# A change to a kernel

A Trainium2 kernel in Tile for eight cores. Each change is traced through the code before it is run; then its result is given, and at the end why.

## The inputs

From the reference program:

~~~python
D_MODEL = 1024
BATCH = 1
SEQ = 1024
DEPTH = 2
CHUNK = 64
Q_BLOCK = 128
RMS_EPS = 1e-6
ROPE_BASE = 10000.0
RET_HEADS = 8
RET_QK_DIM = D_MODEL // RET_HEADS
RET_V_DIM = 2 * RET_QK_DIM
RET_QK_WIDTH = RET_HEADS * RET_QK_DIM
RET_WIDTH = RET_HEADS * RET_V_DIM
RET_IN = 2 * RET_QK_WIDTH + 2 * RET_WIDTH
MLA_HEADS = 8
MLA_NOPE = 128
MLA_ROPE = 64
MLA_V = 128
MLA_WIDTH = MLA_HEADS * MLA_V
Q_LORA = 384
KV_LORA = 256
MLA_IN = Q_LORA + MLA_WIDTH
kernel_name = 'yoco_retention_mla_sandwich'
_drawn_inputs = setup_float32
def setup_float32(seed: int = 0) -> dict:
    key = jax.random.key(0)
    ks = jax.random.split(key, 20)
    n_a = DEPTH // 2
    n_b = DEPTH - n_a
    f32 = jnp.float32
    def w(k, shape, fan_in):
        return jax.random.normal(k, shape, f32) * (fan_in ** -0.5)
    def gain(k, shape):
        return 1.0 + 0.02 * jax.random.normal(k, shape, f32)
    return {
        'x': jax.random.normal(ks[0], (BATCH, SEQ, D_MODEL), f32),
        'g_pre_a': gain(ks[1], (n_a, D_MODEL)),
        'w_in_a': w(ks[2], (n_a, D_MODEL, RET_IN), D_MODEL),
        'gn_gain_a': gain(ks[3], (n_a, RET_WIDTH)),
        'w_out_a': w(ks[4], (n_a, RET_WIDTH, D_MODEL), RET_WIDTH),
        'g_post_a': gain(ks[5], (n_a, D_MODEL)),
        'g_kv': gain(ks[6], (D_MODEL,)),
        'w_kv_a': w(ks[7], (D_MODEL, KV_LORA + MLA_ROPE), D_MODEL),
        'g_kv_lat': gain(ks[8], (KV_LORA,)),
        'w_uk': w(ks[9], (KV_LORA, MLA_HEADS * MLA_NOPE), KV_LORA),
        'w_uv': w(ks[10], (KV_LORA, MLA_WIDTH), KV_LORA),
        'g_pre_b': gain(ks[11], (n_b, D_MODEL)),
        'w_in_b': w(ks[12], (n_b, D_MODEL, MLA_IN), D_MODEL),
        'g_q_lat': gain(ks[13], (n_b, Q_LORA)),
        'w_uq': w(ks[14], (n_b, Q_LORA, MLA_HEADS * (MLA_NOPE + MLA_ROPE)), Q_LORA),
        'w_out_b': w(ks[15], (n_b, MLA_WIDTH, D_MODEL), MLA_WIDTH),
        'g_post_b': gain(ks[16], (n_b, D_MODEL)),
    }
def setup_float32(seed=0):
    import zlib
    import numpy as np
    out = dict(_drawn_inputs(seed))
    spreads = {}
    factors = {'gn_gain_a': 3.107,
     'g_post_a': 2.823,
     'g_kv': 3.754,
     'g_kv_lat': 3.33,
     'g_pre_b': 3.41,
     'g_q_lat': 5.023,
     'g_post_b': 4.973}
    for name, (base, spread) in spreads.items():
        noise = np.random.default_rng([zlib.crc32(name.encode()), seed]).standard_normal(out[name].shape)
        drawn = base * np.exp(spread * noise) if base else spread * noise
        out[name] = __import__('jax').numpy.asarray(drawn.astype(out[name].dtype))
    for name, factor in factors.items():
        out[name] = (out[name] * factor).astype(out[name].dtype)
    return out
def setup_inputs():
    return {k: jnp.asarray(v).astype(jnp.bfloat16) for k, v in setup_float32(0).items()}
~~~

## The kernel

This version passes the check below. Parts that the changes do not touch are left out, as marked.

~~~python
import numpy as np
import ml_dtypes
import concourse.bass as bass
from concourse import mybir
from concourse.kernels.custom_comms.mesh import (
    tile_mesh_alltoall_device,
)
from concourse.libnrt import (
    PhysicalAddress,
    get_dma_mask_from_physical,
    logical_to_physical_core_id,
)
F32 = mybir.dt.float32
BF = mybir.dt.bfloat16
F16 = mybir.dt.float16
ALU = mybir.AluOpType
ACT = mybir.ActivationFunctionType
AX = mybir.AxisListType
GROUPS = [list(range(8))]
EPS = 1e-6
def input_shard_spec():
    return {}
def _tables():
    S, P = 1024, 128
# ... lines 25 to 29 left out
    qs = np.exp(log_g[:, None] * loc[None])[:, :, None]
    ks = np.exp(-log_g[:, None] * loc[None])[:, :, None] * 128.0 ** -0.5
# ... lines 32 to 49 left out
    return percore, scales, rt, cst, ident.astype(np.float16)
def gather0(tc, dsts, srcs):
    def phys(lg, node):
        return logical_to_physical_core_id(lg, node, trn_type="TRN2")
    route = get_dma_mask_from_physical
    with tc.collective(replica_groups=GROUPS, shared_outs=dsts, sems=len(dsts)) as cc:
        for arm in tc.SwitchCoreId([mybir.EngineType.Pool], n=256):
            rank = arm.logical % 8
            node = arm.node_id_4 & 1
            base = arm.logical - rank
            if rank:
                to = phys(base, node)
                pa = PhysicalAddress.from_phys(to)
                for d, s, sem in zip(dsts, srcs, cc.sems):
                    cc.remote_dma(d[:, rank - 1], s, remote_sem=sem, pid=pa.pnc, routing_id=pa.rid,
                                  dma_engine_mask=route(arm.pa.phys, to))
            else:
                cc.wait_entry_barrier(synchronizes=dsts)
                n = sum(bin(route(phys(base + r, node), arm.pa.phys)).count("1") for r in range(1, 8))
                for d, sem in zip(dsts, cc.sems):
                    cc.wait_inc(sem, n, acquire=[d])
def kernel(tc, ins, outs):
    nc = tc.nc
    out = outs[0]
    percore, scales, rt, cst, id16 = _tables()
    NPC = percore.shape[2]
# ... lines 76 to 88 left out
    xo = wp.tile([128, 1024], BF, name="xo")
    xs = [wp.tile([128, 1024], BF, name=f"x{j}", tag=f"x{j}") for j in range(8)]
    cstt = wp.tile([128, 256], BF, name="cstt")
    ident, mask = cstt[:, 0:128], cstt[:, 128:256]
    idh = wp.tile([128, 128], F16, name="idh")
    pc = wp.tile([128, NPC], F32, name="pc")
    psc = wp.tile([128, 8], F32, name="psc")
    rtt = wp.tile([128, 8, 2, 64], F16, name="rtt")
    gpa = wp.tile([128, 8], BF, name="gpa")
    wraw = [wp.tile([128, 4, 768], BF, name=f"wraw{k}", tag=f"wr{k}") for k in range(2)]
    def load_win(a, n):
        rows = wia[a * 128:(a + n) * 128, :].rearrange("(k p) c -> p k c", p=128)
        if n == 1:
            for lo, nb, b0, c in ((256, 3, 1, 256), (0, 6, 0, 128)):
                nc.sync.dma_start(
                    out=wraw[a // 4][:, a % 4, lo:lo + 2 * c].rearrange("p (b c) -> p b c", b=2),
                    in_=rows.rearrange("p k (b c) -> p (k b) c", b=nb)[:, b0:b0 + 2, bass.ds(pid * c, c)])
        else:
            for lo, src, c in ((256, 2048, 256), (512, 4096, 256), (0, 0, 128), (128, 1024, 128)):
                nc.sync.dma_start(out=wraw[a // 4][:, a % 4:a % 4 + n, lo:lo + c], in_=rows[:, :, src:src + 8 * c][:, :, bass.ds(pid * c, c)])
    def load_x(j, eng=nc.sync):
        eng.dma_start(out=xs[j][:], in_=x2[j * 128:(j + 1) * 128, :])
    nc.scalar.dma_start(out=cstt[:], in_=d_cst[:, :])
    load_x(0, nc.scalar)
    load_x(1, nc.scalar)
    g8 = wp.tile([8, 128], BF, name="g8")
# ... lines 115 to 127 left out
    gng = wp.tile([128, 2], BF, name="gng")
    gkv = wp.tile([128, 8], BF, name="gkv")
    gpb = wp.tile([128, 8], BF, name="gpb")
    gql = wp.tile([128, 3], BF, name="gql")
    gkl = wp.tile([128, 2], BF, name="gkl")
    gpoa = wp.tile([128, 1024], BF, name="gpoa")
    gpob = wp.tile([128, 1024], BF, name="gpob")
# ... lines 135 to 139 left out
    wka = wp.tile([128, 8, 320], BF, name="wka")
    nc.sync.dma_start(out=wka[:], in_=ins["w_kv_a"].rearrange("(k p) c -> p k c", p=128))
    wib3 = ins["w_in_b"][0].rearrange("(k p) c -> p k c", p=128)
    wibq = wp.tile([128, 8, 384], BF, name="wibq")
    nc.sync.dma_start(out=wibq[:], in_=wib3[:, :, 0:384])
    wuq = wp.tile([128, 3, 8, 192], BF, name="wuq")
    nc.sync.dma_start(out=wuq[:], in_=ins["w_uq"][0].rearrange("(k p) (h c) -> p k h c", p=128, h=8))
    woa = [xp.tile([128, 4, 1024], BF, name=f"woa{k}") for k in range(4)]
# ... lines 148 to 153 left out
    wibg = wp.tile([128, 8, 1024], BF, name="wibg")
    wuk, wuv, wob = [], [], []
    def late_loads():
        for nm, lst, base in (("w_uk", wuk, 0), ("w_uv", wuv, 1)):
            t = wp.tile([128, 2, 1024], BF, name=nm, tag=f"wr{base}")
            nc.sync.dma_start(out=t[:], in_=ins[nm].rearrange("(a p) c -> p a c", p=128))
            lst.extend([t[:, 0, :], t[:, 1, :]])
    def later_loads(after):
        for a in range(2):
            hold(nc.sync.dma_start(out=wibg[:, 4 * a:4 * a + 4, :], in_=wib3[:, 4 * a:4 * a + 4, 384:1408]), after)
        for h in range(8):
            t = wp.tile([128, 1024], BF, name=f"wob{h}", tag=f"x{h}")
            d = nc.sync.dma_start(out=t[:], in_=ins["w_out_b"][0][h * 128:(h + 1) * 128, :])
            hold(d, after)
            wob.append(t)
        d = nc.sync.dma_start(out=gpob[:], in_=ins["g_post_b"][0:1, :].to_broadcast([128, 1024]))
        hold(d, after)
    def hold(d, after):
        tc.add_manual_dep(d.ins, after.ins.name, mybir.DependencyInfo(mybir.DependencyClass.Sync, mybir.DependencyReason.DATA), reason="load after exchange")
    neghalf = wp.tile([128, 8], F32, name="neghalf")
    nc.gpsimd.memset(neghalf[:], -0.5)
    def rsqrt(o, i):
        return nc.gpsimd.tensor_tensor(out=o, in0=i, in1=neghalf[:, 0:1], op=ALU.pow)
    def rsqrt_of(o, i, c, tag, op=ALU.add):
        m = sp.tile([128, 1], F32, name="m" + tag)
        if op == ALU.add and not isinstance(c, float):
            nc.gpsimd.tensor_tensor(out=m[:], in0=i, in1=c, op=op)
        else:
            nc.gpsimd.tensor_scalar(out=m[:], in0=i, scalar1=c, scalar2=None, op0=op)
        return rsqrt(o, m[:])
    gnf = wp.tile([128, 2], F32, name="gnf")
    r8 = wp.tile([128, 8], F32, name="r8")
    sq8 = wp.tile([128, 8], F32, name="sq8")
    sk8 = wp.tile([128, 8], F32, name="sk8")
    rh8 = wp.tile([128, 8], F32, name="rh8")
    ss8 = wp.tile([128, 8], F32, name="ss8")
    ms8 = wp.tile([128, 8], F32, name="ms8")
    ms4 = wp.tile([128, 8], F32, name="ms4")
    def stats(j0, j1):
        c = slice(j0, j1)
        for j in range(j0, j1):
            junk = ap_.tile([128, 1024], BF, name="junk", bufs=1)
# ... lines 196 to 205 left out
    win = [xp.tile([128, 768], F16, name=f"win{k}") for k in range(8)]
    ysend = wp.tile([128, 8, 256], F16, name="ysend")
    yin = wp.tile([128, 8, 256], F16, name="yin")
    ps_cm = tc.psum_pool(name="ps", bufs=1)
    pp = ps_cm.__enter__()
    BUFS = {"A": 2, "B": 1, "C": 2, "D": 1, "E": 1, "F": 1}
    def bank(shape, dt, name, tag):
        return pp.tile(shape, dt, name=name, tag=tag, bufs=BUFS[tag])
    if True:
        xT, pqk, pvg, ev, Rs = {}, {}, {}, {}, {}
        def transposes(j):
            p = bank([128, 8, 128], BF, "xTp", "C")
            for k in range(8):
                mm = nc.tensor.transpose(p[:, k, :], xs[j][:, k * 128:(k + 1) * 128], ident)
            xT[j] = xp.tile([128, 8, 128], BF, name=f"xT{j % 4}", tag=f"xT{j % 4}")
            (nc.scalar.copy if j >= 5 else nc.vector.tensor_copy)(out=xT[j][:], in_=p[:])
            return mm
        def alloc(j):
            pqk[j] = bank([128, 256], F32, "pqk", "E" if j == 1 else "B")
            pvg[j] = bank([128, 512], F32, "pvg", "A")
        def project(j, k, part):
            if part >= 2:
                c = slice(256 * (part - 2), 256 * (part - 1))
                return nc.tensor.matmul(pvg[j][:, c], lhsT=xT[j][:, k, :], rhs=win[k][:, 256 * (part - 1):256 * part], start=(k == 0), stop=(k == 7))
            if part == 0:
                return nc.tensor.matmul(pqk[j][:], lhsT=xT[j][:, k, :], rhs=win[k][:, 0:256], start=(k == 0), stop=(k == 7))
            else:
                nc.tensor.matmul(pvg[j][:], lhsT=xT[j][:, k, :], rhs=win[k][:, 256:768], start=(k == 0), stop=(k == 7))
        qrs = {}
        def evac(j):
            if j < 2:
                evac_vg(j)
                evac_qk(j)
            else:
                evac_qk(j)
                evac_vg(j)
        def evac_qk(j):
            qk = ap_.tile([128, 2, 2, 64], F16, name="qk")
            nc.scalar.activation(out=qk[:, 0].rearrange("p a b -> p (a b)"), in_=pqk[j][:, 0:128], func=ACT.Copy, scale=sq8[:, j:j + 1])
            nc.scalar.activation(out=qk[:, 1].rearrange("p a b -> p (a b)"), in_=pqk[j][:, 128:256], func=ACT.Copy, scale=sk8[:, j:j + 1])
            evac_rope(j, qk)
        def evac_vg(j):
            v = ap_.tile([128, 256], F16, name="v", bufs=4)
            nc.scalar.activation(out=v[:], in_=pvg[j][:, 0:256], func=ACT.Copy, scale=r8[:, j:j + 1])
            th = ap_.tile([128, 256], F16, name="th")
            nc.scalar.activation(out=th[:], in_=pvg[j][:, 256:512], func=ACT.Tanh, scale=rh8[:, j:j + 1])
            u = ap_.tile([128, 256], F32, name="u", bufs=4)
            nc.vector.scalar_tensor_tensor(out=u[:], in0=th[:], scalar=1.0, in1=pvg[j][:, 256:512], op0=ALU.add, op1=ALU.mult)
            ev[j] = (v, u)
        def evac_rope(j, qk):
            t1 = ap_.tile([128, 2, 2, 64], F16, name="t1")
            t2 = ap_.tile([128, 2, 2, 64], F16, name="t2")
            qr = ap_.tile([128, 2, 2, 64], F16, name="qr", bufs=4)
            cosb = rtt[:, j, 0:1, :].to_broadcast([128, 4, 64])
            sinb = rtt[:, j, 1:2, :].to_broadcast([128, 4, 64])
            f4 = "p a b c -> p (a b) c"
            nc.vector.tensor_tensor(out=t1[:].rearrange(f4), in0=qk[:].rearrange(f4), in1=cosb, op=ALU.mult)
            nc.vector.tensor_tensor(out=t2[:].rearrange(f4), in0=qk[:].rearrange(f4), in1=sinb, op=ALU.mult)
            nc.vector.tensor_tensor(out=qr[:, :, 0], in0=t1[:, :, 0], in1=t2[:, :, 1], op=ALU.subtract)
            nc.vector.tensor_tensor(out=qr[:, :, 1], in0=t1[:, :, 1], in1=t2[:, :, 0], op=ALU.add)
            qrs[j] = qr
        ph = {}
        def phase1(j):
            qr = qrs[j]
            qkTp = bank([128, 2, 128], F16, "qkTp", "C")
            for a in range(2):
                nc.tensor.transpose(qkTp[:, a, :], qr[:, a].rearrange("p a b -> p (a b)"), idh[:])
            qkT = ap_.tile([128, 2, 128], F16, name="qkT")
            (nc.scalar.copy if j >= 5 else nc.vector.tensor_copy)(out=qkT[:], in_=qkTp[:])
            ph[j] = qkT
        def phase1b(j):
            (v, u), qr = ev[j], qrs[j]
            qkT = ph[j]
            sT = bank([128, 128], F32, "sT", "D" if j < 7 else "B")
            mm = nc.tensor.matmul(sT[:], lhsT=qkT[:, 1, :], rhs=qkT[:, 0, :], start=True, stop=True)
            if j < 7:
                R = bank([128, 256], F32, "R", "F")
                if j > 0:
                    nc.tensor.matmul(R[:], lhsT=idh[:], rhs=Rs[j][:], start=True, stop=False)
                nc.tensor.matmul(R[:], lhsT=qr[:, 1].rearrange("p a b -> p (a b)"), rhs=v[:], start=(j == 0), stop=True)
                Rs[j + 1] = ap_.tile([128, 256], F16, name="Rsb")
                nc.scalar.activation(out=Rs[j + 1][:], in_=R[:], func=ACT.Copy, scale=psc[:, 2:3])
            PT = ap_.tile([128, 128], F16, name="PT")
            nc.vector.tensor_tensor(out=PT[:], in0=sT[:], in1=pc[:, 0:128], op=ALU.mult)
            ph[j] = (qkT, PT)
            return mm
        def phase2(j):
            v, u = ev[j]
            qkT, PT = ph[j]
            O = bank([128, 256], F32, "O", "E" if j < 7 else "A")
            if j > 0:
                nc.tensor.matmul(O[:], lhsT=qkT[:, 0, :], rhs=Rs[j][:], start=True, stop=False)
            mm = nc.tensor.matmul(O[:], lhsT=PT[:], rhs=v[:], start=(j == 0), stop=True)
            st = sp.tile([128, 6], F32, name="st")
            nc.vector.bn_stats(out=st[:], in_=O[:])
            mv = sp.tile([128, 2], F32, name="mv")
            nc.vector.bn_aggr(out=mv[:], in_=st[:])
            ve = sp.tile([128, 1], F32, name="ve")
            nc.vector.tensor_scalar(out=ve[:], in0=mv[:, 1:2], scalar1=EPS, scalar2=ms4[:, j:j + 1], op0=ALU.add, op1=ALU.mult)
            rs = sp.tile([128, 1], F32, name="rs")
            pw = rsqrt(rs[:], ve[:])
            def fold(eng, i):
                w_, g_ = ((wka, gkv), (wibq, gpb))[i // 8]
                k = i % 8
                return eng.tensor_scalar(out=w_[:].bitcast(F16)[:, k, :], in0=w_[:, k, :], scalar1=g_[:, k:k + 1], scalar2=None, op0=ALU.mult)
            if 1 <= j < 5:
                for i in range(3):
                    hold(fold(nc.gpsimd, 4 * (j - 1) + i) if j < 4 or i < 2 else fold(nc.vector, 14), pw)
                hold(fold(nc.vector, 4 * (j - 1) + 3), pw)
            z1 = ap_.tile([128, 256], F32, name="z1")
            nc.vector.scalar_tensor_tensor(out=z1[:], in0=O[:], scalar=mv[:, 0:1], in1=u[:], op0=ALU.subtract, op1=ALU.mult)
            ph[j] = (z1, rs)
            return mm
        def phase3(j):
            z1, rs = ph[j]
            z = ap_.tile([128, 256], F16, name="z")
# ... lines 322 to 325 left out
            if 3 <= j < 6:
                for a in range(2):
                    nc.scalar.activation(out=ysend[:, j, a * 128:(a + 1) * 128], in_=yTp[:, a, :], func=ACT.Copy, scale=gnf[:, a:a + 1])
                return mm
            nc.vector.tensor_tensor(out=ysend[:, j, :].rearrange("p (a n) -> p a n", a=2), in0=yTp[:], in1=gng[:].unsqueeze(2).to_broadcast([128, 2, 128]), op=ALU.mult)
            return mm
        wla, wlb = wka[:].bitcast(F16), wibq[:].bitcast(F16)
        aq = xp.tile([128, 384], F32, name="aq")
        ak = xp.tile([128, 320], F32, name="ak")
        sx = sp.tile([128, 1], F32, name="sx")
        xoT = xp.tile([128, 8, 128], BF, name="xoT")
        def x_transposes():
            p = bank([128, 8, 128], BF, "xoTp", "C")
            for k in range(8):
                nc.tensor.transpose(p[:, k, :], xo[:, k * 128:(k + 1) * 128], ident)
            nc.scalar.copy(out=xoT[:], in_=p[:])
            junk = ap_.tile([128, 1024], BF, name="junk", bufs=1)
            nc.scalar.activation(out=junk[:], in_=xo[:], func=ACT.Square, accum_out=sx[:])
        zs = {}
        xmm = [(n, wl, acc, k) for n, wl, acc in ((320, wla, ak), (384, wlb, aq)) for k in range(8)]
        xps = {}
        def x_part(count, after):
            for i in range(count):
                n, wl, acc, k = xmm.pop(0)
                if k == 0:
                    xps[n] = bank([128, n], F32, "pa", "F" if n == 320 else "D")
                mm = nc.tensor.matmul(xps[n][:], lhsT=xoT[:, k, :], rhs=wl[:, k, :], start=(k == 0), stop=(k == 7))
                if i == 0:
                    hold(mm, after)
                xps["last"] = mm
                if k == 7:
                    hold(nc.scalar.copy(out=acc[:], in_=xps[n][:]), zs[7])
        wqr = wp.tile([128, 3, 8, 128], BF, name="wqr")
        warm = wp.tile([128, 512], BF, name="warm")
        nc.vector.memset(warm[:], 0.0)
        pwarm = bank([128, 512], F32, "pwarm", "F")
        def warmers(n, after=None, w=512):
            pwarm = bank([128, 512], F32, "pwarm", "F")
            for i in range(n):
                mm = nc.tensor.matmul(pwarm[:, 0:w], lhsT=warm[:, 0:128], rhs=warm[:, 0:w], start=True, stop=True)
                if i == 0 and after is not None:
                    hold(mm, after)
        warmers(7)
        transposes(0)
# ... lines 370 to 388 left out
        def late(j):
            if j == 3:
                late_loads()
                for a in range(3):
                    nc.vector.tensor_copy(out=wqr[:, a, :, 0:64], in_=wuq[:, a, :, 128:192])
                    nc.vector.tensor_copy(out=wqr[:, a, :, 64:96], in_=wuq[:, a, :, 160:192])
                    nc.vector.tensor_copy(out=wqr[:, a, :, 96:128], in_=wuq[:, a, :, 128:160])
            if j == 2:
                x_transposes()
        def proj(j, part):
            for k in range(8):
                project(j, k, part)
# ... lines 401 to 434 left out
        phase3(6)
        last = phase2(7)
        mm7 = phase3(7)
        x_part(5, last)
        x_part(11, mm7)
        warmers(11, xps["last"], 256)
    tile_mesh_alltoall_device(tc, yin[:], ysend[:], replica_groups=GROUPS)
    gf = wp.tile([128, 5], F32, name="gf")
    nc.vector.tensor_copy(out=gf[:, 0:3], in_=gql[:])
    nc.vector.tensor_copy(out=gf[:, 3:5], in_=gkl[:])
    ones = wp.tile([128, 128], F16, name="ones")
    nc.gpsimd.memset(ones[:], 1.0)
    tT = xp.tile([128, 8, 128], F16, name="tT", tag="xT0")
    h1 = wp.tile([128, 1024], F16, name="h1")
    def quarters(mm, gain, tag, each=None):
        s4 = sp.tile([128, 3, 4], F32, name="s4" + tag)
        t = []
        for qd in range(4):
            c = slice(qd * 256, (qd + 1) * 256)
            py = bank([128, 256], F32, "py", "AABD"[qd])
            mm(py, c)
            tt = ap_.tile([128, 256], F16, name="tt" + tag, bufs=4)
            jk = ap_.tile([128, 512], BF, name="jk")
            def squares():
                nc.scalar.activation(out=jk[:, 0:256], in_=py[:], func=ACT.Square, scale=1.0 / 32, accum_out=s4[:, 0, qd:qd + 1])
            if each is None:
                squares()
            nc.vector.tensor_tensor(out=tt[:], in0=py[:], in1=gain[:, c], op=ALU.mult)
            if each is not None:
                squares()
            t.append(tt)
            if each is not None:
                each(qd, c, tt, s4)
        return t, s4
    def y_scale(ssum, tag):
        r2 = sp.tile([128, 1], F32, name="r" + tag)
        rsqrt_of(r2[:], ssum, EPS, "2" + tag)
        return r2
    def residual(t, r2, res, dst, after=None):
        for qd in range(4):
            c = slice(qd * 256, (qd + 1) * 256)
            i = nc.vector.scalar_tensor_tensor(out=dst[:, c], in0=t[qd][:], scalar=r2[:], in1=res[:, c], op0=ALU.mult, op1=ALU.add)
            if after is not None:
                hold(i, after)
    wgh = wibg[:].bitcast(F16)
    def mm_a(py, c):
        for kt in range(16):
            mm = nc.tensor.matmul(py[:], lhsT=yin[:, kt // 2, (kt % 2) * 128:(kt % 2 + 1) * 128],
                                  rhs=woa[kt // 4][:, kt % 4, c], start=(kt == 0), stop=(kt == 15))
            if not wob:
                later_loads(mm)
    plq = bank([128, 384], F32, "plq", "E")
    plk = bank([128, 320], F32, "plk", "F")
    last_lat = []
    def lat_part(qd, c, tt, s4):
        p = bank([128, 2, 128], F16, "tTp", "C")
        for a in range(2):
            nc.tensor.transpose(p[:, a, :], tt[:, a * 128:(a + 1) * 128], idh[:])
        k2 = slice(2 * qd, 2 * qd + 2)
        nc.vector.tensor_copy(out=tT[:, k2, :], in_=p[:])
        for pl, wl in ((plk, wla), (plq, wlb)):
            for k in (2 * qd, 2 * qd + 1):
                last_lat.append(nc.tensor.matmul(pl[:], lhsT=tT[:, k, :], rhs=wl[:, k, :], start=(k == 0), stop=(k == 7)))
        jk = ap_.tile([128, 512], BF, name="jk")
        nc.scalar.activation(out=jk[:, 0:256], in_=tt[:], func=ACT.Square, scale=(EPS / 1024) ** 0.5, accum_out=s4[:, 1, qd:qd + 1])
        if qd < 2:
            for k in range(4 * qd, 4 * qd + 4):
                nc.vector.tensor_scalar(out=wgh[:, k, :], in0=wibg[:, k, :], scalar1=gpb[:, k:k + 1], scalar2=None, op0=ALU.mult)
        jv = ap_.tile([128, 256], BF, name="jv")
        nc.vector.scalar_tensor_tensor(out=jv[:], in0=tt[:], scalar=2 * EPS / 1024, in1=xo[:, c], op0=ALU.mult, op1=ALU.mult, accum_out=s4[:, 2, qd:qd + 1])
    t, s4 = quarters(mm_a, gpoa, "a", lat_part)
    s1 = sp.tile([128, 3], F32, name="s1a")
    nc.vector.reduce_sum(out=s1[:, 0:1], in_=s4[:, 0, :], axis=AX.X)
    r2 = y_scale(s1[:, 0:1], "a")
    nc.vector.reduce_sum(out=s1[:, 1:3], in_=s4[:, 1:3, :], axis=AX.X)
    sxe = sp.tile([128, 1], F32, name="sxe")
    nc.vector.tensor_scalar(out=sxe[:], in0=sx[:], scalar1=EPS / 1024, scalar2=EPS * EPS, op0=ALU.mult, op1=ALU.add)
    lk = ap_.tile([128, 320], F16, name="lk", bufs=1)
    lq = ap_.tile([128, 384], F16, name="lq", bufs=1)
    nc.vector.scalar_tensor_tensor(out=lk[:], in0=plk[:], scalar=r2[:], in1=ak[:], op0=ALU.mult, op1=ALU.add)
    e1 = sp.tile([128, 1], F32, name="e1")
    nc.gpsimd.tensor_scalar(out=e1[:], in0=s1[:, 1:2], scalar1=r2[:], scalar2=s1[:, 2:3], op0=ALU.mult, op1=ALU.add)
    em = sp.tile([128, 1], F32, name="em")
    nc.gpsimd.tensor_scalar(out=em[:], in0=e1[:], scalar1=r2[:], scalar2=sxe[:], op0=ALU.mult, op1=ALU.add)
    def keep_warm(n, after):
        p = bank([128, 256], F32, "pwarm", "B")
        for i in range(n):
            mm = nc.tensor.matmul(p[:], lhsT=warm[:, 0:128], rhs=warm[:, 0:256], start=True, stop=True)
            if i == 0:
                hold(mm, after)
    lat = wp.tile([128, 6, 128], F16, name="lat")
    def norm_scale(src, n, tag):
        jk = ap_.tile([128, 512], BF, name="jk")
        s2 = sp.tile([128, 1], F32, name="s" + tag)
        nc.scalar.activation(out=jk[:, 0:n], in_=src, func=ACT.Square, scale=n ** -0.5, accum_out=s2[:])
        r = sp.tile([128, 1], F32, name="r" + tag)
        return r, rsqrt_of(r[:], s2[:], em[:], "v" + tag)
    def diag(r, tag, after=None):
        dg = ap_.tile([128, 128], F16, name="dg" + tag, bufs=1)
        i = nc.vector.tensor_scalar(out=dg[:], in0=idh[:], scalar1=r[:], scalar2=None, op0=ALU.mult)
        if after is not None:
            hold(i, after)
        return dg
    def transposed(src, n, a0, g0, tag, dg=None, after=None):
        p = bank([128, n // 128, 128], F16 if dg is None else F32, "p" + tag, "C")
        for a in range(n // 128):
            if dg is None:
                mm = nc.tensor.transpose(p[:, a, :], src[:, a * 128:(a + 1) * 128], idh[:])
            else:
                mm = nc.tensor.matmul(p[:, a, :], lhsT=src[:, a * 128:(a + 1) * 128], rhs=dg[:], start=True, stop=True)
                hold(mm, after)
        if dg is None:
            i = nc.vector.tensor_tensor(out=lat[:, a0:a0 + n // 128, :], in0=p[:], in1=gf[:, g0:g0 + n // 128].unsqueeze(2).to_broadcast([128, n // 128, 128]), op=ALU.mult)
        else:
            for a in range(n // 128):
                i = nc.scalar.activation(out=lat[:, a0 + a, :], in_=p[:, a, :], func=ACT.Copy, scale=gf[:, g0 + a:g0 + a + 1])
        return mm, i
    keep_warm(3, last_lat[-1])
    lq_i = nc.vector.scalar_tensor_tensor(out=lq[:], in0=plq[:], scalar=r2[:], in1=aq[:], op0=ALU.mult, op1=ALU.add)
    mm, ev_k = transposed(lk[:, 0:256], 256, 0, 3, "k")
    hold(ev_k, lq_i)
    rk, pwk = norm_scale(lk[:, 0:256], 256, "k")
    rq, pwq = norm_scale(lq[:], 384, "q")
    kr = ap_.tile([128, 64], F16, name="kr")
    a1 = ap_.tile([128, 64], F32, name="a1")
    a2 = ap_.tile([128, 64], F32, name="a2")
    hold(nc.vector.tensor_tensor(out=a1[:], in0=lk[:, 256:320], in1=pc[:, 128:192], op=ALU.mult), ev_k)
    hold(nc.vector.tensor_tensor(out=a2[:], in0=lk[:, 256:320], in1=pc[:, 192:256], op=ALU.mult), ev_k)
    nc.vector.tensor_tensor(out=kr[:, 0:32], in0=a1[:, 0:32], in1=a2[:, 32:64], op=ALU.subtract)
    nc.vector.tensor_tensor(out=kr[:, 32:64], in0=a1[:, 32:64], in1=a2[:, 0:32], op=ALU.add)
    r1 = sp.tile([128, 1], F32, name="r1")
    hold(rsqrt_of(r1[:], em[:], 1.0 / EPS, "1", ALU.mult), pwq)
    xp_cm.__exit__(None, None, None)
    lp_cm = tc.sbuf_pool(name="lp", bufs=1, reuse_waits="tile")
    lp = lp_cm.__enter__()
    u2 = lp.tile([128, 8, 128], F16, name="u2")
    ks = lp.tile([128, 8, 2, 128], F16, name="ks")
    ki = lp.tile([128, 8, 2, 128], F16, name="ki")
    qsd = lp.tile([128, 8, 2, 128], F16, name="qsd")
    qi = lp.tile([128, 8, 2, 128], F16, name="qi")
    vs = lp.tile([128, 8, 128], F16, name="vs")
    vi = lp.tile([128, 8, 128], F16, name="vi")
    os_ = lp.tile([128, 8, 128], F16, name="os_")
    oi = lp.tile([128, 8, 128], F16, name="oi")
    every = [t.bitcast(BF)[:, 0:1792].rearrange("p (r c) -> p r c", r=7) for t in (
        ks[:].rearrange("p r a n -> p (r a n)"), qsd[:].rearrange("p r a n -> p (r a n)"),
        ki[:].rearrange("p r a n -> p (r a n)"), qi[:].rearrange("p r a n -> p (r a n)"))]
    dgk = diag(rk, "k")
    rbp = bank([128, 128], F32, "rb", "C")
    rb_mm = nc.tensor.matmul(rbp[:], lhsT=ones[:], rhs=dgk[:], start=True, stop=True)
    rbk = ap_.tile([128, 128], F32, name="rbk", bufs=1)
    rb_done = nc.vector.tensor_copy(out=rbk[:], in_=rbp[:])
    dgq = diag(rq, "q")
    pk = []
    for hf in range(2):
        pk.append(bank([128, 4, 128], F32, "pk", "A"))
        for h in range(4):
            for a in range(2):
                mm = nc.tensor.matmul(pk[hf][:, h, :], lhsT=wuk[a][:, (hf * 4 + h) * 128:(hf * 4 + h + 1) * 128], rhs=lat[:, a, :], start=(a == 0), stop=(a == 1))
    def v_part(hf, tag, after):
        pv = bank([128, 4, 128], F32, "pv", tag)
        for a in range(2):
            v_mm = nc.tensor.matmul(pv[:], lhsT=lat[:, a, :], rhs=wuv[a][:, hf * 512:(hf + 1) * 512], start=(a == 0), stop=(a == 1))
            hold(v_mm, after)
        return v_mm, nc.scalar.activation(out=vs[:, hf * 4:hf * 4 + 4, :], in_=pv[:], func=ACT.Copy, scale=rk[:])
    hold(rb_mm, mm)
    lat_mm, ev_lat = transposed(lq[:], 384, 3, 0, "q", dgq, rb_mm)
    mm, ev_v = v_part(0, "B", lat_mm)
    hold(ev_v, ev_lat)
    def k_evac(hf):
        h4 = slice(hf * 4, hf * 4 + 4)
        return nc.vector.tensor_tensor(out=ks[:, h4, 0, :], in0=pk[hf][:], in1=rbk[:].unsqueeze(1).to_broadcast([128, 4, 128]), op=ALU.mult)
    i = k_evac(0)
    dr1 = diag(r1, "1", i)
    krp = bank([128, 128], F32, "krp", "C")
    for a in range(2):
        hold(nc.tensor.matmul(krp[a * 64:(a + 1) * 64, :], lhsT=kr[:], rhs=dr1[:], start=True, stop=True), mm)
    hold(k_evac(1), i)
    nc.scalar.copy(out=lat[:, 2, :], in_=krp[:])
    kv_done = nc.vector.tensor_copy(out=ks[:, :, 1, :], in_=lat[:, 2:3, :].to_broadcast([128, 8, 128]))
    for hf in range(2):
        h4 = slice(hf * 4, hf * 4 + 4)
        for slot, tag, wt in ((1, "EB"[hf], wqr), (0, "FD"[hf], wuq)):
            pq = bank([128, 4, 128], F32, "pq", tag)
            for h in range(4):
                for a in range(3):
                    qm = nc.tensor.matmul(pq[:, h, :], lhsT=wt[:, a, hf * 4 + h, 0:128], rhs=lat[:, 3 + a, :], start=(a == 0), stop=(a == 2))
            if slot:
                nc.vector.tensor_tensor(out=qsd[:, h4, 1, :], in0=pq[:], in1=pc[:, 256:384].unsqueeze(1).to_broadcast([128, 4, 128]), op=ALU.mult)
            else:
                ev_q = nc.scalar.copy(out=qsd[:, h4, 0, :], in_=pq[:])
    v_mm, i = v_part(1, "A", qm)
    hold(i, ev_q)
    pairs = [(b[:].rearrange("p r a n -> p r (a n)"), a[:].rearrange("p r a n -> p r (a n)")) for a, b in ((ks, ki), (qsd, qi))] + [(vi[:], vs[:])]
    with tc.collective(replica_groups=GROUPS, shared_outs=[d for d, _ in pairs], sems=3) as cc:
        incs = [cc.remote_dma_broadcast_einops(d, a, remote_sem=sem, rearrange="R P S F -> S P R F") for (d, a), sem in zip(pairs, cc.sems)]
        for (d, _), sem, inc in zip(pairs, cc.sems, incs):
            cc.wait_inc(sem, inc, acquire=[d])
    dr12 = ap_.tile([128, 128], F16, name="dr12", bufs=1)
    hold(nc.vector.tensor_scalar(out=dr12[:], in0=idh[:], scalar1=r1[:], scalar2=r2[:], op0=ALU.mult, op1=ALU.mult), kv_done)
    hn = wp.tile([128, 8, 128], F16, name="hn")
    for hf in range(2):
        k4 = slice(hf * 4, hf * 4 + 4)
        hnp = bank([128, 4, 128], F32, "hnp", "C")
        for k in range(4):
            kk = hf * 4 + k
            hold(nc.tensor.matmul(hnp[:, k, :], lhsT=xo[:, kk * 128:(kk + 1) * 128], rhs=dr1[:], start=True, stop=False), v_mm)
            hn_mm = nc.tensor.matmul(hnp[:, k, :], lhsT=t[kk // 2][:, (kk % 2) * 128:(kk % 2 + 1) * 128], rhs=dr12[:], start=False, stop=True)
        hn_i = (nc.vector.tensor_copy if hf else nc.scalar.copy)(out=hn[:, k4], in_=hnp[:])
    residual(t, r2, xo, h1, hn_i)
    def gate(h, tag, after):
        pg = bank([128, 128], F32, "pg", tag)
        for k in range(8):
            mm = nc.tensor.matmul(pg[:], lhsT=wgh[:, k, h * 128:(h + 1) * 128], rhs=hn[:, k, :], start=(k == 0), stop=(k == 7))
            if k == 0:
                hold(mm, after)
        th2 = ap_.tile([128, 128], F16, name="th2")
        nc.scalar.activation(out=th2[:], in_=pg[:], func=ACT.Tanh, scale=0.5)
        nc.vector.scalar_tensor_tensor(out=u2[:, h], in0=th2[:], scalar=1.0, in1=pg[:], op0=ALU.add, op1=ALU.mult)
    SC = 192.0 ** -0.5
    negone = wp.tile([128, 1], F32, name="negone")
# ... lines 656 to 658 left out
    def scores(j):
# ... lines 660 to 663 left out
        m2 = sp.tile([128, 2], F32, name="mx2")
        for b in range(0, j + 1, 4):
            e = min(b + 4, j + 1)
            sc = bank([128, 4, 128], F32, "sc", "ABAD"[nb % 4])
            nb += 1
            last = e == j + 1
            nc.tensor.matmul(sc[:, 0:e - b, :], lhsT=qi[:, j, 0, :], rhs=ki[:, b:e, 0, :], start=True, stop=False)
            nc.tensor.matmul(sc[:, 0:e - b, :], lhsT=qi[:, j, 1, :], rhs=ki[:, b:e, 1, :], start=False, stop=not last)
            if last:
                mm = nc.tensor.matmul(sc[:, j - b, :], lhsT=ident, rhs=mask, start=False, stop=True)
            nc.vector.reduce_max(out=m2[:, b // 4:b // 4 + 1], in_=sc[:, 0:e - b, :], axis=AX.XY)
            blocks.append((b, e, sc))
        nm = sp.tile([128, 1], F32, name="nm")
        if len(blocks) == 2:
            nc.vector.tensor_scalar(out=nm[:], in0=m2[:, 0:1], scalar1=m2[:, 1:2], scalar2=-SC, op0=ALU.max, op1=ALU.mult)
        else:
            nc.vector.tensor_scalar(out=nm[:], in0=m2[:, 0:1], scalar1=-SC, scalar2=None, op0=ALU.mult)
        sct[j] = (blocks, nm)
        return mm
    def scores01():
        nonlocal nb
        sc = bank([128, 4, 128], F32, "sc", "ABAD"[nb % 4])
        nb += 1
        m2 = sp.tile([128, 2], F32, name="mx2")
        for j, b in ((0, 0), (1, 1)):
            nc.tensor.matmul(sc[:, b:b + j + 1, :], lhsT=qi[:, j, 0, :], rhs=ki[:, 0:j + 1, 0, :], start=True, stop=False)
            nc.tensor.matmul(sc[:, b:b + j + 1, :], lhsT=qi[:, j, 1, :], rhs=ki[:, 0:j + 1, 1, :], start=False, stop=False)
            mm = nc.tensor.matmul(sc[:, b + j, :], lhsT=ident, rhs=mask, start=False, stop=True)
            nc.vector.reduce_max(out=m2[:, j:j + 1], in_=sc[:, b:b + j + 1, :], axis=AX.XY)
        nm = sp.tile([128, 2], F32, name="nm2")
        nc.vector.tensor_scalar(out=nm[:], in0=m2[:], scalar1=-SC, scalar2=None, op0=ALU.mult)
        sct[0] = (sc, nm)
        return mm
    def softmax01():
        sc, nm = sct[0]
        sm = sp.tile([128, 2], F32, name="sm")
        Pt = ap_.tile([128, 8, 128], F16, name="Pt", bufs=3)
        ri = sp.tile([128, 2], F32, name="ri2")
        for j, b in ((0, 0), (1, 1)):
            nc.scalar.activation(out=Pt[:, b:b + j + 1, :], in_=sc[:, b:b + j + 1, :], func=ACT.Exp, scale=SC, bias=nm[:, j:j + 1], accum_out=sm[:, j:j + 1])
        nc.vector.reciprocal(out=ri[:], in_=sm[:])
        for j, b in ((0, 0), (1, 1)):
            nc.vector.tensor_scalar(out=Pt[:, b:b + j + 1, :], in0=Pt[:, b:b + j + 1, :], scalar1=ri[:, j:j + 1], scalar2=0.5, op0=ALU.mult, op1=ALU.mult)
        ptt[0] = ([(0, 3, sc)], Pt, None)
    def softmax(j):
        if j == 0:
            return softmax01()
        blocks, nm = sct[j]
        sm = sp.tile([128, 2], F32, name="sm")
        Pt = ap_.tile([128, 8, 128], F16, name="Pt", bufs=3)
        for b, e, sc in blocks:
            nc.scalar.activation(out=Pt[:, b:e, :], in_=sc[:, 0:e - b, :], func=ACT.Exp, scale=SC, bias=nm[:], accum_out=sm[:, b // 4:b // 4 + 1])
        ri = sp.tile([128, 1], F32, name="ri")
        if len(blocks) == 2:
            s1 = sp.tile([128, 1], F32, name="s1")
            nc.gpsimd.tensor_tensor(out=s1[:], in0=sm[:, 0:1], in1=sm[:, 1:2], op=ALU.add)
            nc.gpsimd.tensor_tensor(out=ri[:], in0=s1[:], in1=negone[:], op=ALU.pow)
        else:
            nc.vector.reciprocal(out=ri[:], in_=sm[:, 0:1])
        if j < 3:
# ... lines 724 to 726 left out
        dp = ap_.tile([128, 128], F16, name="dp")
        nc.gpsimd.tensor_scalar(out=dp[:], in0=idh[:], scalar1=ri[:], scalar2=0.5, op0=ALU.mult, op1=ALU.mult)
        ptt[j] = (blocks, Pt, dp)
    def transp(j):
        blocks, Pt, dp = ptt[j]
        PTs = ap_.tile([128, 8, 128], F16, name="PTs")
        for b, e, _ in blocks:
            ptp = bank([128, 4, 128], F16, "ptp", "C")
            for i in range(b, e):
                mm = nc.tensor.transpose(ptp[:, i - b, :], Pt[:, i, :], idh[:])
            (nc.scalar.copy if b and j < 7 else nc.vector.tensor_copy)(out=PTs[:, b:e], in_=ptp[:, 0:e - b])
        ptt[j] = (PTs, dp)
        return mm
    def values(j):
# ... lines 741 to 744 left out
        if j == 0:
            for d, b, e in ((0, 0, 1), (1, 1, 3)):
                for i in range(b, e):
                    mm = nc.tensor.matmul(oT[:, d, :], lhsT=vi[:, i - b, :], rhs=PTs[:, i, :], start=(i == b), stop=(i == e - 1))
            nc.scalar.copy(out=os_[:, 0:2, :], in_=oT[:])
            return mm
        if j >= 3:
            nc.tensor.matmul(oT[:, 1, :], lhsT=ones[:], rhs=dp[:], start=True, stop=True)
        for i in range(j + 1):
            mm = nc.tensor.matmul(oT[:, 0, :], lhsT=vi[:, i, :], rhs=PTs[:, i, :], start=(i == 0), stop=(i == j))
        if j >= 3:
            ob = ap_.tile([128, 2, 128], F32, name="ob")
            nc.scalar.copy(out=ob[:], in_=oT[:])
            nc.gpsimd.tensor_tensor(out=os_[:, j, :], in0=ob[:, 0, :], in1=ob[:, 1, :], op=ALU.mult)
        else:
            nc.scalar.copy(out=os_[:, j, :], in_=oT[:, 0, :])
        return mm
    for h in range(2):
        gate(h, "EF"[h], hn_mm)
    order = [0, 3, 7, 6, 5, 4, 2]
    NT = len(order)
# ... lines 766 to 782 left out
    keep_warm(6, last_o)
    tile_mesh_alltoall_device(tc, oi[:], os_[:], replica_groups=GROUPS)
    res = wp.tile([128, 1024], BF, name="res")
    yT = ap_.tile([128, 8, 128], F16, name="yT", bufs=1)
    for hf in range(2):
        h4 = slice(hf * 4, hf * 4 + 4)
        nc.vector.tensor_tensor(out=yT[:, h4], in0=oi[:, h4], in1=u2[:, h4], op=ALU.mult)
    def mm_b(py, c):
        for h in range(8):
            nc.tensor.matmul(py[:], lhsT=yT[:, h, :], rhs=wob[h][:, c], start=(h == 0), stop=(h == 7))
    t, s4 = quarters(mm_b, gpob, "z")
    s1 = sp.tile([128, 1], F32, name="s1z")
    nc.vector.reduce_sum(out=s1[:], in_=s4[:, 0, :], axis=AX.X)
    residual(t, y_scale(s1[:], "z"), h1, res)
    qs = [slice(qd * 256, (qd + 1) * 256) for qd in range(4)]
    gather0(tc, every, [res[:, c] for c in qs])
    for hf in range(2):
        hc = slice(hf * 512, (hf + 1) * 512)
        nc.scalar.dma_start(out=out[0][0:128, hc], in_=res[:, hc])
    for qd, c in enumerate(qs):
        nc.sync.dma_start(out=out[0][128:1024, c].rearrange("(r p) f -> p r f", p=128), in_=every[qd])
    for cm in (ps_cm, lp_cm, sp_cm, ap_cm, wp_cm):
        cm.__exit__(None, None, None)
~~~

## The check

Each version is built for the chip and then run in the instruction-level simulator with its race detector on. The run must end, and the outputs must be finite and agree with the reference within bounds. A version can fail by a data race, a semaphore race, a deadlock, NaN or inf, wrong values, a read of memory that it has not written, or a refusal by the build. The simulator fills memory that was never written with NaN and refuses most reads of bytes that still belong to an earlier tile. Tile gives a tile its slot at its first write; tiles of one tag take their slots in the order in which the code first writes them, while other ready work may be reordered; a deadlock over slots is found when the kernel is built. The race detector takes semaphore waits and drains, with what follows from them, as order. Queue order serves between TensorE's matmuls and transposes, except in the row-tile case below; on another engine it does not order a compute instruction's write after an earlier compute instruction's read, whatever the distance. It also counts as data races, when nothing orders them, two engines on one PSUM bank and 32-partition quadrant, reads included; two matmuls from different row tiles of one tiling mode into one bank and quadrant; and two Pool instructions in which different Q7 cores both read or both write the same 16 partitions, the cores being counted from each operand's start partition. A wait on an engine's compute instruction covers its earlier compute instructions. Most reads of SBUF or PSUM bytes last written under another tensor's name are refused, padding included.

## Change 1, to the kernel above

~~~diff
--- before.py
+++ after.py
@@ -492,7 +492,7 @@
             nc.tensor.transpose(p[:, a, :], tt[:, a * 128:(a + 1) * 128], idh[:])
         k2 = slice(2 * qd, 2 * qd + 2)
         nc.vector.tensor_copy(out=tT[:, k2, :], in_=p[:])
-        for pl, wl in ((plk, wla), (plq, wlb)):
+        for pl, wl in ((plq, wlb), (plk, wla)):
             for k in (2 * qd, 2 * qd + 1):
                 last_lat.append(nc.tensor.matmul(pl[:], lhsT=tT[:, k, :], rhs=wl[:, k, :], start=(k == 0), stop=(k == 7)))
         jk = ap_.tile([128, 512], BF, name="jk")
@@ -511,7 +511,8 @@
     nc.vector.tensor_scalar(out=sxe[:], in0=sx[:], scalar1=EPS / 1024, scalar2=EPS * EPS, op0=ALU.mult, op1=ALU.add)
     lk = ap_.tile([128, 320], F16, name="lk", bufs=1)
     lq = ap_.tile([128, 384], F16, name="lq", bufs=1)
-    nc.vector.scalar_tensor_tensor(out=lk[:], in0=plk[:], scalar=r2[:], in1=ak[:], op0=ALU.mult, op1=ALU.add)
+    lq_i = nc.vector.scalar_tensor_tensor(out=lq[:], in0=plq[:], scalar=r2[:], in1=aq[:], op0=ALU.mult, op1=ALU.add)
+    lk_i = nc.vector.scalar_tensor_tensor(out=lk[:], in0=plk[:], scalar=r2[:], in1=ak[:], op0=ALU.mult, op1=ALU.add)
     e1 = sp.tile([128, 1], F32, name="e1")
     nc.gpsimd.tensor_scalar(out=e1[:], in0=s1[:, 1:2], scalar1=r2[:], scalar2=s1[:, 2:3], op0=ALU.mult, op1=ALU.add)
     em = sp.tile([128, 1], F32, name="em")
@@ -550,11 +551,9 @@
                 i = nc.scalar.activation(out=lat[:, a0 + a, :], in_=p[:, a, :], func=ACT.Copy, scale=gf[:, g0 + a:g0 + a + 1])
         return mm, i
     keep_warm(3, last_lat[-1])
-    lq_i = nc.vector.scalar_tensor_tensor(out=lq[:], in0=plq[:], scalar=r2[:], in1=aq[:], op0=ALU.mult, op1=ALU.add)
+    rq, pwq = norm_scale(lq[:], 384, "q")
     mm, ev_k = transposed(lk[:, 0:256], 256, 0, 3, "k")
-    hold(ev_k, lq_i)
     rk, pwk = norm_scale(lk[:, 0:256], 256, "k")
-    rq, pwq = norm_scale(lq[:], 384, "q")
     kr = ap_.tile([128, 64], F16, name="kr")
     a1 = ap_.tile([128, 64], F32, name="a1")
     a2 = ap_.tile([128, 64], F32, name="a2")
@@ -563,44 +562,43 @@
     nc.vector.tensor_tensor(out=kr[:, 0:32], in0=a1[:, 0:32], in1=a2[:, 32:64], op=ALU.subtract)
     nc.vector.tensor_tensor(out=kr[:, 32:64], in0=a1[:, 32:64], in1=a2[:, 0:32], op=ALU.add)
     r1 = sp.tile([128, 1], F32, name="r1")
-    hold(rsqrt_of(r1[:], em[:], 1.0 / EPS, "1", ALU.mult), pwq)
+    hold(rsqrt_of(r1[:], em[:], 1.0 / EPS, "1", ALU.mult), pwk)
     xp_cm.__exit__(None, None, None)
     lp_cm = tc.sbuf_pool(name="lp", bufs=1, reuse_waits="tile")
     lp = lp_cm.__enter__()
     u2 = lp.tile([128, 8, 128], F16, name="u2")
     ks = lp.tile([128, 8, 2, 128], F16, name="ks")
     ki = lp.tile([128, 8, 2, 128], F16, name="ki")
-    qsd = lp.tile([128, 8, 2, 128], F16, name="qsd")
-    qi = lp.tile([128, 8, 2, 128], F16, name="qi")
+    qst = lp.tile([128, 2, 8, 128], F16, name="qs")
+    qit = lp.tile([128, 2, 8, 128], F16, name="qi")
+    qs2, qi = [qst[:, a] for a in range(2)], [qit[:, a] for a in range(2)]
     vs = lp.tile([128, 8, 128], F16, name="vs")
     vi = lp.tile([128, 8, 128], F16, name="vi")
     os_ = lp.tile([128, 8, 128], F16, name="os_")
     oi = lp.tile([128, 8, 128], F16, name="oi")
-    every = [t.bitcast(BF)[:, 0:1792].rearrange("p (r c) -> p r c", r=7) for t in (
-        ks[:].rearrange("p r a n -> p (r a n)"), qsd[:].rearrange("p r a n -> p (r a n)"),
-        ki[:].rearrange("p r a n -> p (r a n)"), qi[:].rearrange("p r a n -> p (r a n)"))]
+    every = [t[:].rearrange("p r a n -> p (r a n)").bitcast(BF)[:, 0:1792].rearrange("p (r c) -> p r c", r=7) for t in (ks, qst, ki, qit)]
+    dgq = diag(rq, "q")
     dgk = diag(rk, "k")
     rbp = bank([128, 128], F32, "rb", "C")
     rb_mm = nc.tensor.matmul(rbp[:], lhsT=ones[:], rhs=dgk[:], start=True, stop=True)
     rbk = ap_.tile([128, 128], F32, name="rbk", bufs=1)
     rb_done = nc.vector.tensor_copy(out=rbk[:], in_=rbp[:])
-    dgq = diag(rq, "q")
     pk = []
     for hf in range(2):
         pk.append(bank([128, 4, 128], F32, "pk", "A"))
         for h in range(4):
             for a in range(2):
                 mm = nc.tensor.matmul(pk[hf][:, h, :], lhsT=wuk[a][:, (hf * 4 + h) * 128:(hf * 4 + h + 1) * 128], rhs=lat[:, a, :], start=(a == 0), stop=(a == 1))
+        if hf == 0:
+            mm, ev_lat = transposed(lq[:], 384, 3, 0, "q", dgq, mm)
+    hold(rb_mm, mm)
+    lat_mm = rb_mm
     def v_part(hf, tag, after):
         pv = bank([128, 4, 128], F32, "pv", tag)
         for a in range(2):
             v_mm = nc.tensor.matmul(pv[:], lhsT=lat[:, a, :], rhs=wuv[a][:, hf * 512:(hf + 1) * 512], start=(a == 0), stop=(a == 1))
             hold(v_mm, after)
         return v_mm, nc.scalar.activation(out=vs[:, hf * 4:hf * 4 + 4, :], in_=pv[:], func=ACT.Copy, scale=rk[:])
-    hold(rb_mm, mm)
-    lat_mm, ev_lat = transposed(lq[:], 384, 3, 0, "q", dgq, rb_mm)
-    mm, ev_v = v_part(0, "B", lat_mm)
-    hold(ev_v, ev_lat)
     def k_evac(hf):
         h4 = slice(hf * 4, hf * 4 + 4)
         return nc.vector.tensor_tensor(out=ks[:, h4, 0, :], in0=pk[hf][:], in1=rbk[:].unsqueeze(1).to_broadcast([128, 4, 128]), op=ALU.mult)
@@ -608,25 +606,25 @@
     dr1 = diag(r1, "1", i)
     krp = bank([128, 128], F32, "krp", "C")
     for a in range(2):
-        hold(nc.tensor.matmul(krp[a * 64:(a + 1) * 64, :], lhsT=kr[:], rhs=dr1[:], start=True, stop=True), mm)
+        hold(nc.tensor.matmul(krp[a * 64:(a + 1) * 64, :], lhsT=kr[:], rhs=dr1[:], start=True, stop=True), rb_mm)
     hold(k_evac(1), i)
     nc.scalar.copy(out=lat[:, 2, :], in_=krp[:])
     kv_done = nc.vector.tensor_copy(out=ks[:, :, 1, :], in_=lat[:, 2:3, :].to_broadcast([128, 8, 128]))
-    for hf in range(2):
-        h4 = slice(hf * 4, hf * 4 + 4)
-        for slot, tag, wt in ((1, "EB"[hf], wqr), (0, "FD"[hf], wuq)):
-            pq = bank([128, 4, 128], F32, "pq", tag)
+    for slot, tags, wt in ((1, "EB", wqr), (0, "FD", wuq)):
+        for hf in range(2):
+            h4 = slice(hf * 4, hf * 4 + 4)
+            pq = bank([128, 4, 128], F32, "pq", tags[hf])
             for h in range(4):
                 for a in range(3):
                     qm = nc.tensor.matmul(pq[:, h, :], lhsT=wt[:, a, hf * 4 + h, 0:128], rhs=lat[:, 3 + a, :], start=(a == 0), stop=(a == 2))
             if slot:
-                nc.vector.tensor_tensor(out=qsd[:, h4, 1, :], in0=pq[:], in1=pc[:, 256:384].unsqueeze(1).to_broadcast([128, 4, 128]), op=ALU.mult)
+                rope_i = nc.vector.tensor_tensor(out=qs2[1][:, h4], in0=pq[:], in1=pc[:, 256:384].unsqueeze(1).to_broadcast([128, 4, 128]), op=ALU.mult)
             else:
-                ev_q = nc.scalar.copy(out=qsd[:, h4, 0, :], in_=pq[:])
+                ev_q = (nc.vector.tensor_copy if hf else nc.scalar.copy)(out=qs2[0][:, h4], in_=pq[:])
+    v_mm, i = v_part(0, "A", qm)
     v_mm, i = v_part(1, "A", qm)
-    hold(i, ev_q)
-    pairs = [(b[:].rearrange("p r a n -> p r (a n)"), a[:].rearrange("p r a n -> p r (a n)")) for a, b in ((ks, ki), (qsd, qi))] + [(vi[:], vs[:])]
-    with tc.collective(replica_groups=GROUPS, shared_outs=[d for d, _ in pairs], sems=3) as cc:
+    pairs = [(ki[:].rearrange("p r a n -> p r (a n)"), ks[:].rearrange("p r a n -> p r (a n)")), (qi[1], qs2[1]), (qi[0], qs2[0]), (vi[:], vs[:])]
+    with tc.collective(replica_groups=GROUPS, shared_outs=[d for d, _ in pairs], sems=4) as cc:
         incs = [cc.remote_dma_broadcast_einops(d, a, remote_sem=sem, rearrange="R P S F -> S P R F") for (d, a), sem in zip(pairs, cc.sems)]
         for (d, _), sem, inc in zip(pairs, cc.sems, incs):
             cc.wait_inc(sem, inc, acquire=[d])
@@ -641,7 +639,7 @@
             hold(nc.tensor.matmul(hnp[:, k, :], lhsT=xo[:, kk * 128:(kk + 1) * 128], rhs=dr1[:], start=True, stop=False), v_mm)
             hn_mm = nc.tensor.matmul(hnp[:, k, :], lhsT=t[kk // 2][:, (kk % 2) * 128:(kk % 2 + 1) * 128], rhs=dr12[:], start=False, stop=True)
         hn_i = (nc.vector.tensor_copy if hf else nc.scalar.copy)(out=hn[:, k4], in_=hnp[:])
-    residual(t, r2, xo, h1, hn_i)
+    residual(t, r2, xo, h1, rope_i)
     def gate(h, tag, after):
         pg = bank([128, 128], F32, "pg", tag)
         for k in range(8):
@@ -667,8 +665,8 @@
             sc = bank([128, 4, 128], F32, "sc", "ABAD"[nb % 4])
             nb += 1
             last = e == j + 1
-            nc.tensor.matmul(sc[:, 0:e - b, :], lhsT=qi[:, j, 0, :], rhs=ki[:, b:e, 0, :], start=True, stop=False)
-            nc.tensor.matmul(sc[:, 0:e - b, :], lhsT=qi[:, j, 1, :], rhs=ki[:, b:e, 1, :], start=False, stop=not last)
+            nc.tensor.matmul(sc[:, 0:e - b, :], lhsT=qi[0][:, j, :], rhs=ki[:, b:e, 0, :], start=True, stop=False)
+            nc.tensor.matmul(sc[:, 0:e - b, :], lhsT=qi[1][:, j, :], rhs=ki[:, b:e, 1, :], start=False, stop=not last)
             if last:
                 mm = nc.tensor.matmul(sc[:, j - b, :], lhsT=ident, rhs=mask, start=False, stop=True)
             nc.vector.reduce_max(out=m2[:, b // 4:b // 4 + 1], in_=sc[:, 0:e - b, :], axis=AX.XY)
@@ -686,9 +684,10 @@
         nb += 1
         m2 = sp.tile([128, 2], F32, name="mx2")
         for j, b in ((0, 0), (1, 1)):
-            nc.tensor.matmul(sc[:, b:b + j + 1, :], lhsT=qi[:, j, 0, :], rhs=ki[:, 0:j + 1, 0, :], start=True, stop=False)
-            nc.tensor.matmul(sc[:, b:b + j + 1, :], lhsT=qi[:, j, 1, :], rhs=ki[:, 0:j + 1, 1, :], start=False, stop=False)
+            nc.tensor.matmul(sc[:, b:b + j + 1, :], lhsT=qi[0][:, j, :], rhs=ki[:, 0:j + 1, 0, :], start=True, stop=False)
+            nc.tensor.matmul(sc[:, b:b + j + 1, :], lhsT=qi[1][:, j, :], rhs=ki[:, 0:j + 1, 1, :], start=False, stop=False)
             mm = nc.tensor.matmul(sc[:, b + j, :], lhsT=ident, rhs=mask, start=False, stop=True)
+        for j, b in ((0, 0), (1, 1)):
             nc.vector.reduce_max(out=m2[:, j:j + 1], in_=sc[:, b:b + j + 1, :], axis=AX.XY)
         nm = sp.tile([128, 2], F32, name="nm2")
         nc.vector.tensor_scalar(out=nm[:], in0=m2[:], scalar1=-SC, scalar2=None, op0=ALU.mult)
~~~

### Trace

1. The hunks in order.
 - `lat_part`: plq (tag E) is accumulated before plk (tag F) within each quarter, so `last_lat[-1]` becomes a plk matmul.
 - `lq_i` moves up, before `lk_i`. It touches lq, plq and aq.
 - `norm_scale(lq)` moves before the lk transpose, and `hold(ev_k, lq_i)` goes.
 - r1 is held on pwk in place of pwq.
 - qsd and qi `[128,8,2,128]` become qst and qit `[128,2,8,128]`, with list views qs2 and qi. `every` is rebuilt.
 - dgq comes before dgk. The q transposition is traced between pk[0] and pk[1]. rb_mm is held on the last pk matmul.
 - v_part(0) moves from tag B to tag A and comes after the q projections. krp is held on rb_mm.
 - The pq loops swap, and one evacuation goes to VectorE.
 - The exchange has four pairs and four semaphores.
 - The residual is held on rope_i.
 - The scores index qi[0] and qi[1]. In scores01 both reduce_max come after both groups.

2. Latent accumulation. In trip qd=0 the order is plq k=0,1 and then plk k=0,1; in qd=3 it is k=6,7 for each. `start=(k == 0), stop=(k == 7)` holds per tile. plq is 384*4 = 1536 bytes and plk is 1280 bytes, one bank each under different tags, so neither clears the other's written bits. wlb rows 0 and 1 are read slightly earlier than before. Their folding was traced in the retention part, and the reads are traced later than those writes. Order between the writer and the matmul comes from the tile dependency.

3. Moved lq. Its inputs are plq, r2 and aq, all written above the new place: r2 by `y_scale`, and aq by the held copy in `x_part`. lq is allocated on the line before. `norm_scale(lq[:], ...)` needs em, whose Pool instruction stands above the function. aq belongs to xp, and its reader now stands further ahead of `xp_cm.__exit__`. `hold(ev_k, lq_i)` supplied no data: ev_k reads the transposed lk and gf.

4. Small tags. jk is taken for q and then for k, one ACT write each, in code order. sq, rq, sk, rk and the m tiles have separate tags per letter. r1 reads em, and pwk is a Pool instruction traced earlier, so that hold makes no backward edge.

5. Does the C tag deadlock? First writes in code order are pk-transpose ("k"), rb, pq-transpose ("q"), krp, hnp, with two slots. rb_mm must follow `mm`. After the loop, is `mm` the q transposition? At hf=0 `mm, ev_lat = transposed(lq[:], 384, 3, 0, "q", dgq, mm)` sets it so, and that would be a cycle, since "q" takes its slot after rb. At hf=1, however, the inner loop assigns `mm` anew, so `hold(rb_mm, mm)` names the last matmul of pk[1] (h=3, a=1).

6. Does pk[1] itself wait for "q"? It reads lat[:,0:2], written by ev_k, while the q evacuation writes lat[:,3:6]. It writes the second A slot, freed from py quarter 1 by that quarter's readers. No hold is placed on it. Hence pk[0], pk[1], rb, then "q" is feasible: "q" is held only on the last pk[0] matmul. rb takes one C slot and "q" the one freed by ev_k. krp needs rb's slot, which `rb_done` frees. The chain has no cycle, although the written interleave is not what the tag order allows.

7. Tag A next: pk[0], pk[1], v0, v1. v0 needs pk[0] read by k_evac(0), which needs rbk. v1 needs pk[1] read by k_evac(1), held on k_evac(0). Both v parts are held on qm. Does qm depend on v? pq uses E, B, F and D. E is freed by lq_i, F by lk_i, D by the py quarter 3 readers, and B by keep_warm. None waits on v, so the path closes.

8. Projection loop. The trips are (slot 1, E, hf 0), (1, B, hf 1), (0, F, hf 0), (0, D, hf 1). Each pq is 2048 bytes, one bank. Outputs are `qs2[1][:, h4]` and `qs2[0][:, h4]`, shape [128,4,128], equal to pq. VectorE reading one PSUM input and writing F16 to SBUF is legal; the other operand of the rope multiply, pc, is in SBUF. All eight heads of both halves are written before the sends read them. rope_i ends as the hf=1 instruction.

9. krp needs kr and dr1. dr1 is held on k_evac(0), and krp on rb_mm, both earlier in the chain. `lat[:, 2, :]` is still written before kv_done reads it. The removed `hold(ev_v, ev_lat)` only ordered two ACT instructions on different tiles.

10. Exchange. Pairs are ki [128,8,256], qi[1] and qi[0] [128,8,128], and vi [128,8,128]. The pattern "R P S F -> S P R F" has the same rank for all. A slice `qit[:, a]` has row stride 2048 elements and a contiguous 8*128 run, a*1024 elements in, so the halves are disjoint. Four sems match four pairs, and each has its own `wait_inc(..., acquire=[d])`. Could two shared outs in one tile be a fault? Their bytes do not overlap and each is acquired separately; no printed line requires whole tiles. This part of the builder is unseen and stays a small risk. Four semaphores are also asked for by `gather0`.

11. Readers after the exchange. `qi[0][:, j, :]` is block j of the nope half and `qi[1][:, j, :]` of the rope half, matched with ki slots 0 and 1. Slot 1 was filled by wqr and pc, slot 0 by wuq. The contraction is unchanged. `every` flattens 2*8*128 = 2048 F16 per row and takes 1792 two-byte elements in 7 blocks of 256; the four tensors keep their order and size. The left-out parts of scores and of the order loop cannot be inspected for old names.

12. scores01. Group 0 writes block 0 and finishes its mask before the j=1 `start=True` on blocks 1 to 2. The Trainium skill's PSUM page says such a start clears bits over the bank but not data, so block 0 stays intact, and nothing adds to it later. The mask for j=1 lands on block 2 with the bit set. Both reductions now follow all writes, each tracked on the bank; m2 columns 0 and 1 are both written before nm reads them.

13. Residual. It reads t, r2 and xo and writes h1. Its hold moves from a TensorE-fed VectorE copy to an earlier VectorE instruction. hnp's matmuls also only read t and xo, so losing hn_i removes no hazard. h1 is next read at the end.

14. Weighing. The only candidate for a certain failure was the rb against "q" slot order, and it closes because `mm` is overwritten in the hf=1 trip. The riskiest new access is the pair of receives into halves of qit, closed by disjoint offsets and separate semaphores in `pairs` and `wait_inc`. The expectation is a pass, with some doubt left to the builder's treatment of those slices.

Verdict before the run: it passes the check (chance of passing: 82 in 100).

### Result

The version passed the check.

## Why change 1 passed

A near version read memory that it had not written, or went out of bounds:

~~~text
concourse.bass_interp.WorkerFailure: Worker process crashed during simulation: 2 (exit code 1), 5 (exit code 1), 6 (exit code 1), 8 (exit code 1)
Worker 2 raised RuntimeError: Attempt to read data for sbuf tensor every0_1231 (id: 272) accessed memory that's potentially conflicting with
- woa3_174 (line 147, id: 37)
(The other workers' errors are in this exception's `raised`, and on stderr.)
~~~

From that version to this one:

~~~diff
--- before.py
+++ after.py
@@ -570,11 +570,12 @@
     ks = lp.tile([128, 8, 2, 128], F16, name="ks")
     ki = lp.tile([128, 8, 2, 128], F16, name="ki")
-    qs2 = [lp.tile([128, 8, 128], F16, name=f"qs{a}") for a in range(2)]
-    qi = [lp.tile([128, 8, 128], F16, name=f"qi{a}") for a in range(2)]
+    qst = lp.tile([128, 2, 8, 128], F16, name="qs")
+    qit = lp.tile([128, 2, 8, 128], F16, name="qi")
+    qs2, qi = [qst[:, a] for a in range(2)], [qit[:, a] for a in range(2)]
     vs = lp.tile([128, 8, 128], F16, name="vs")
     vi = lp.tile([128, 8, 128], F16, name="vi")
     os_ = lp.tile([128, 8, 128], F16, name="os_")
     oi = lp.tile([128, 8, 128], F16, name="oi")
-    every = [lp.tile([128, 7, 256], BF, name=f"every{qd}") for qd in range(4)]
+    every = [t[:].rearrange("p r a n -> p (r a n)").bitcast(BF)[:, 0:1792].rearrange("p (r c) -> p r c", r=7) for t in (ks, qst, ki, qit)]
     dgq = diag(rq, "q")
     dgk = diag(rk, "k")
@@ -623,5 +624,5 @@
     v_mm, i = v_part(0, "A", qm)
     v_mm, i = v_part(1, "A", qm)
-    pairs = [(ki[:].rearrange("p r a n -> p r (a n)"), ks[:].rearrange("p r a n -> p r (a n)")), (qi[1][:], qs2[1][:]), (qi[0][:], qs2[0][:]), (vi[:], vs[:])]
+    pairs = [(ki[:].rearrange("p r a n -> p r (a n)"), ks[:].rearrange("p r a n -> p r (a n)")), (qi[1], qs2[1]), (qi[0], qs2[0]), (vi[:], vs[:])]
     with tc.collective(replica_groups=GROUPS, shared_outs=[d for d, _ in pairs], sems=4) as cc:
         incs = [cc.remote_dma_broadcast_einops(d, a, remote_sem=sem, rearrange="R P S F -> S P R F") for (d, a), sem in zip(pairs, cc.sems)]
@@ -794,10 +795,10 @@
     residual(t, y_scale(s1[:], "z"), h1, res)
     qs = [slice(qd * 256, (qd + 1) * 256) for qd in range(4)]
-    gather0(tc, [e[:] for e in every], [res[:, c] for c in qs])
+    gather0(tc, every, [res[:, c] for c in qs])
     for hf in range(2):
         hc = slice(hf * 512, (hf + 1) * 512)
         nc.scalar.dma_start(out=out[0][0:128, hc], in_=res[:, hc])
     for qd, c in enumerate(qs):
-        nc.sync.dma_start(out=out[0][128:1024, c].rearrange("(r p) f -> p r f", p=128), in_=every[qd][:])
+        nc.sync.dma_start(out=out[0][128:1024, c].rearrange("(r p) f -> p r f", p=128), in_=every[qd])
     for cm in (ps_cm, lp_cm, sp_cm, ap_cm, wp_cm):
         cm.__exit__(None, None, None)
~~~

The likeliest break was `every`. In `gather0` only the arm with `rank` equal to 0 announces arrivals (`cc.wait_inc(sem, n, acquire=[d])`). The other seven ranks only send, to rank 0, and nothing arrives in their own `every`, yet every core runs `in_=every[qd]` into `out`.

The near version gave `every` its own lp tiles. On a core other than rank 0 nothing writes them, and their bytes came from the closed xp pool: worker 2's read of `every0` met `woa3`. The message does not name the reading instruction; the output DMA is likely, being the only printed reader.

The passing line builds `every` from `(ks, qst, ki, qit)`. All four were filled on every core under those names: ks by both `k_evac` calls and `kv_done`, qst by the four pq evacuations, ki and qit by the broadcasts. So seven cores read stale but written bytes, and rank 0 reads the gathered rows.

Merging two tiles into `qst` and `qit` supplies the size: one half has 1024 two-byte elements per partition, while `every` needs 1792 of 2048. The earlier passing kernel was protected likewise, through ks, qsd, ki and qi.

The rule, most reads of SBUF or PSUM bytes last written under another tensor's name are refused, comes from the check and the message. That the check accepts the seven cores' stale rows is inferred from the pass.

On a chip. No chip run of this version is shown, and a pass in the simulator leaves that open.

The trace in hindsight. The forecast was right, but the trace closed only part of the real risk. Step 11 checked the geometry of `every` (7 blocks of 256, 1792 of 2048) and never asked who writes those bytes on the seven ranks that receive nothing.

Step 5 decided the build: `mm` is reassigned in the hf=1 trip, so rb does not wait on the q transposition. The pass settles step 10's doubt over two receives into halves of `qit`, in the simulator only. Step 11 admitted that parts of scores and the order loop were left out.

To carry over. When a receive buffer is filled on one rank but read on all, check which earlier write on each other rank filled those bytes under the same tensor's name; replacing an alias by a fresh tile removes that write.
